# A change to a kernel

A Trainium2 kernel in Tile. Each change is traced through the code before it is run; then its result is given, and at the end why.

## The inputs

From the reference program:

~~~python
D_MODEL = 1024
BATCH = 1
SEQ = 256
DEPTH = 2
HEAD_DIM = 64
D_MIX = D_MODEL
N_HEADS_A = 4
N_HEADS_B = 4
N_HEADS_C = D_MIX // HEAD_DIM - N_HEADS_A - N_HEADS_B
ROPE_DIM = HEAD_DIM // 4
ROPE_THETA = 500000.0
MOBA_BLOCK = 256
MOBA_TOPK = 3
DSA_TOPK = 256
IDX_HEADS = 8
IDX_DIM = 64
Q_BLOCK = 128
D_FF = 2816
N_MOD = 9
RMS_EPS = 1e-6
NEG = -1e30
SPLIT_SIZES = (N_HEADS_A * HEAD_DIM, N_HEADS_A * HEAD_DIM, N_HEADS_A * HEAD_DIM,
               N_HEADS_B * HEAD_DIM, N_HEADS_B * HEAD_DIM, N_HEADS_B * HEAD_DIM,
               IDX_HEADS * IDX_DIM, IDX_DIM, IDX_HEADS,
               N_HEADS_C * HEAD_DIM, N_HEADS_C * HEAD_DIM, N_HEADS_C * HEAD_DIM)
D_IN = sum(SPLIT_SIZES)
DEPTH_2 = 4
N_MIXERS = 3
N_A = (DEPTH_2 + 2) // 3
N_B = (DEPTH_2 + 1) // 3
N_C = DEPTH_2 // 3
EPS = 1e-6
CONV_W = 4
N_MEM = 256
M_D_INNER = 2 * D_MODEL
M_HEAD_DIM = 64
M_HEADS = M_D_INNER // M_HEAD_DIM
M_GROUPS = 8
M_STATE = 128
M_IN = M_D_INNER + M_CONV_DIM + M_HEADS
def setup_inputs(seed=0):
    out = dict(first_inputs(seed))
    for name, value in second_inputs(seed + 1).items():
        if name != "x":
            out[name + "_2"] = value
    return out
def setup_inputs(seed=0):
    import zlib
    import numpy as np
    out = dict(_drawn_inputs(seed))
    spreads = {}
    factors = {'qk_g': 8.0,
     'out_g': 3.321,
     'ln_xattn_2': 8.0,
     'ln_mem_2': 8.0,
     'ln_ffn_2': 2.743,
     'm_conv_b_2': 6.522,
     'm_d_2': 4.96,
     'm_norm_w_2': 3.453,
     'h_lower_bounds_2': 8.0,
     'h_norm_w_2': 7.475,
     'g_a_log_2': 2.693,
     'g_norm_w_2': 8.0,
     'f_conv_b_2': 8.0}
    for name, (base, spread) in spreads.items():
        noise = np.random.default_rng([zlib.crc32(name.encode()), seed]).standard_normal(out[name].shape)
        drawn = base * np.exp(spread * noise) if base else spread * noise
        out[name] = __import__('jax').numpy.asarray(drawn.astype(out[name].dtype))
    for name, factor in factors.items():
        out[name] = (out[name] * factor).astype(out[name].dtype)
    return out
~~~

## The kernel

This version passes the check below. Parts that the changes do not touch are left out, as marked.

~~~python
from contextlib import ExitStack, contextmanager
import numpy as np
import concourse.bass as bass
import concourse.tile as tile
from concourse import mybir
F32 = mybir.dt.float32
F32R = mybir.dt.float32r
BF16 = mybir.dt.bfloat16
AF = mybir.ActivationFunctionType
OP = mybir.AluOpType
AX = mybir.AxisListType
PSUM = bass.MemoryType.PSUM
P = 128
T = 256
D = 1024
KC = D // P
FF = 2816
DEPTH = 2
DEPTH2 = 4
EPS = 1e-6
BIG = -1e30
COLS = [
# ... lines 23 to 28 left out
NMEM = 32
COFF, NCOL = {}, 0
# ... lines 31 to 33 left out
CONSTS = ["ident", "upper", "lstrict", "ntri", "tri64", "ctri64", "block64", "supper"]
# ... lines 35 to 56 left out
def _prepare(i):
    i = {k: np.ascontiguousarray(np.asarray(v)) for k, v in i.items()}
    def cols(a):
        return a.reshape(-1, P).T
    def pad(a):
        out = np.zeros((a.shape[0], P), a.dtype)
        out[:, : a.shape[1]] = a
        return out.T
    def pad32(a):
        out = np.zeros((a.shape[0], P), a.dtype)
        out[:, 32 : 32 + a.shape[1]] = a
        return out.T
    def up(w, order=None):
        lead, n = w.shape[:-2], w.shape[-1]
        w = w.reshape(-1, KC, P, n // P, P)
        if order is not None:
            w = w[:, :, :, order]
        nb = w.shape[3]
        w = w.reshape(-1, KC, P, nb // 2, 2 * P).transpose(0, 3, 2, 1, 4)
        return np.ascontiguousarray(w).reshape(*lead, nb // 2, P, KC * 2 * P)
    def down(w):
        lead, k = w.shape[:-2], w.shape[-2]
        w = w.reshape(-1, k // 256, 2, P, D).transpose(0, 1, 3, 2, 4)
        return np.ascontiguousarray(w).reshape(*lead, k // 256, P, 2 * D)
    def wide(w):
        lead, n = w.shape[:-2], w.shape[-1]
        w = w.reshape(-1, 2, 4, P, n).transpose(0, 1, 3, 2, 4)
        return np.ascontiguousarray(w).reshape(*lead, 2, P, 4 * n)
    def flat(w):
        lead, n = w.shape[:-2], w.shape[-1]
        w = w.reshape(-1, KC, P, n).transpose(0, 2, 1, 3)
        return np.ascontiguousarray(w).reshape(*lead, P, KC * n)
# ... lines 89 to 139 left out
def _shape_like(prepared):
    return {k: v.shape for k, v in prepared.items()}
class Normed:
    def __init__(self, net, e, sums, cols=False, out=None):
        self.net, self.e, self.sums, self.cols, self.out, self.r, self.then = net, e, sums, cols, out, None, None
    def finish(self):
        self.r = self.net.rstd(self.sums, self.cols, self.out)
        if self.then is not None:
            self.then()
class Net:
    def __init__(self, tc, a, out):
        self.tc, self.nc, self.a, self.out = tc, tc.nc, a, out
        self.es = ExitStack()
        pool = lambda name, bufs, **k: self.es.enter_context(tc.tile_pool(name=name, bufs=bufs, **k))
# ... lines 154 to 167 left out
    def phase(self, name):
        before = self.tp
        with self.tc.tile_pool(name=self.name(name), bufs=2, reuse_waits="tile") as p:
            self.tp = p
            yield
        self.tp = before
    def name(self, s):
        self.n += 1
        return f"{s}{self.n}"
    def t(self, shape, tag, dtype=F32, bufs=None, pool=None):
        pool = pool or self.tp
        k = {} if bufs is None else {"bufs": bufs}
        return pool.tile(list(shape), dtype, tag=tag, name=self.name(tag), **k)
    def bank(self, tag, bufs):
        return self.ps.tile([P, 512], F32, tag=tag, name=self.name(tag), bufs=bufs)
    def acc_bank(self):
        return self.bank("acc", 4)
    def up_bank(self):
        return self.bank("up", 2)
    def ms_bank(self):
        return self.bank("ms", 2)
    def col(self, name, k=0, w=1):
        o = COFF[name] + k
        return self.cols[:, o : o + w]
    def split(self, src, hi, lo, engine=None):
        a = self.nc.scalar.activation(hi, src, AF.Copy)
        return a, (engine or self.nc.vector).tensor_tensor(lo, src, hi.bitcast(F32), op=OP.subtract)
    def slab(self, src, n=2048):
        w = self.t([P, 2048], "w", pool=self.wp)[:, :n]
        if not self.first:
            self.nc.sync.dma_start(w, src)
        hi = self.t([P, 2048], "wh", F32R, pool=self.sp)[:, :n]
# ... lines 200 to 211 left out
    def up_slab(self, src):
        h, l = self.slab(src)
        return h.rearrange("p (k n) -> p k n", k=KC), l.rearrange("p (k n) -> p k n", k=KC)
    def down_slab(self, src):
        h, l = self.slab(src)
        return h.rearrange("p (k n) -> p k n", k=2), l.rearrange("p (k n) -> p k n", k=2)
    def mm(self, out, lhsT, rhs, start, stop):
        self.link(self.nc.tensor.matmul(out, lhsT=lhsT, rhs=rhs, start=start, stop=stop, skip_group_check=True))
    def link(self, ins):
        if self.chain:
            self.after(ins, self.linked)
        self.linked = ins
    @contextmanager
    def chained(self):
        before, self.chain = self.chain, True
        yield
        self.chain = before
    def mm3(self, out, a, b, start, stop):
        self.mm(out, a[0], b[0], start, False)
        self.mm(out, a[0], b[1], False, False)
        self.mm(out, a[1], b[0], False, stop)
    def transpose(self, out, src, n=P):
        self.link(self.nc.tensor.transpose(out, src, self.ident[:n, :n]))
    def rsqrt(self, out, src, scale):
        self.act(out, src, AF.Ln, bias=self.eps, scale=scale)
        self.act(out, out, AF.Exp, scale=-0.5)
    def newton(self, r, src, scale, n):
        nc = self.nc
        v, w = self.t([P, n], "nwv"), self.t([P, n], "nww")
        nc.vector.tensor_scalar(v, src, scale, EPS, op0=OP.mult, op1=OP.add)
        nc.vector.tensor_tensor(w, r, r, op=OP.mult)
        nc.vector.tensor_tensor(w, w, v, op=OP.mult)
        nc.vector.tensor_scalar(w, w, -0.5, 1.5, op0=OP.mult, op1=OP.add)
        nc.vector.tensor_tensor(r, r, w, op=OP.mult)
    def after(self, ins, before):
        if before is not None:
            self.tc.add_manual_dep(
                ins.ins, before.ins.name,
                mybir.DependencyInfo(mybir.DependencyClass.NoSync, mybir.DependencyReason.DATA), reason="order",
            )
        return ins
    def act(self, out, src, func, **k):
        name = "silu_and_others" if func == AF.Silu else "natural_log_exp_and_others"
        if name != self.table:
            self.loaded = self.nc.scalar.preload_act_table_set(name)
            for ins in self.used:
                self.after(self.loaded, ins)
            self.table, self.used = name, []
        self.used.append(self.after(self.nc.scalar.activation(out, src, func, **k), self.loaded))
    def silu(self, out, src, bias=0.0):
        self.act(out, src, AF.Silu, bias=bias)
    def load_cols(self):
        k = COFF["ln_mem"] + NMEM
        self.nc.sync.dma_start(self.cols[:, k:], self.a["cols"][:, k:])
    def load_first(self):
        self.cols = self.cp.tile([P, NCOL], F32, name="cols")
        k = COFF["ln_mem"] + NMEM
        self.nc.sync.dma_start(self.cols[:, :k], self.a["cols"][:, :k])
    def tables(self):
        self.x = None
        self.memr, self.memr_tile = None, self.cp.tile([P, T + 2], F32, name="memr")
        self.keys = [self.dp.tile([P, KC * T], F32, name=f"memk{i}") for i in range(DEPTH2)]
        self.values = [self.dp.tile([P, 2 * D], F32, name=f"memv{i}") for i in range(DEPTH2)]
    def load_x(self):
        self.x = self.cp.tile([P, KC, T], F32, name="xT")
        self.nc.sync.dma_start(self.x, self.a["xT"].rearrange("p (k t) -> p k t", k=KC))
    def start_consts(self):
        nc, c = self.nc, self.cp
        self.ones = c.tile([P, P], F32, name="ones")
        nc.vector.memset(self.ones, 1.0)
        self.nones = c.tile([P, P], F32, name="nones")
        nc.vector.memset(self.nones, -1.0)
        self.eps = c.tile([P, 1], F32, name="eps")
        nc.vector.memset(self.eps, EPS)
        self.one = c.tile([P, 1], F32, name="one")
        nc.vector.memset(self.one, 1.0)
        self.silu_c = None
        self.mod = c.tile([P, DEPTH, 72], F32, name="mod")
        self.modA = c.tile([P, DEPTH, 3, 8], F32, name="modA")
        self.modG = c.tile([P, DEPTH, 3, 8], F32, name="modG")
    def load_consts(self):
        nc, a, c = self.nc, self.a, self.cp
        nk = len(CONSTS) * P
        k = c.tile([P, nk + 64], F32, name="consts")
# ... lines 296 to 299 left out
        self.qkg = c.tile([P, DEPTH, 4, 64], F32, name="qkg")
        nc.sync.dma_start(self.qkg, a["qkg"].rearrange("p (l k d) -> p l k d", l=DEPTH, k=4))
        self.identb = c.tile([P, P], BF16, name="identb")
        nc.vector.tensor_copy(self.identb, self.ident)
        self.causb = c.tile([P, P], BF16, name="causb")
# ... lines 305 to 307 left out
        self.strictb = c.tile([P, P], BF16, name="strictb")
# ... lines 309 to 346 left out
    def run_side(self, n=1):
        for _ in range(n):
            if self.side:
                self.ada_slab(*self.side.pop(0))
    def need(self, l, chunk):
        while any(s[0] == l and s[1] // 4 == chunk for s in self.side):
            self.run_side()
    def mod_cols(self, l, i):
        nc = self.nc
        self.need(l, 3 * i)
        self.need(l, 3 * i + 1)
        m = self.mod[:, l].rearrange("p (i j n) -> p i j n", i=3, j=3)
        A = self.modA[:, l, i]
        nc.vector.scalar_tensor_tensor(
            A, m[:, i, 1], 1.0, self.col("norm_g", (l * 3 + i) * 8, 8), op0=OP.add, op1=OP.mult
        )
        return A, m[:, i, 0]
    def mod_gate(self, l, i, f):
        self.need(l, 3 * i + 2)
        m = self.mod[:, l].rearrange("p (i j n) -> p i j n", i=3, j=3)
        if f == 1.0:
            return m[:, i, 2]
        G = self.modG[:, l, i]
        self.nc.vector.tensor_scalar(G, m[:, i, 2], f, None, op0=OP.mult)
        return G
# ... lines 372 to 386 left out
    def sums_of(self, x):
        q = None
        for b in range(4):
            q = self.square_sums(b, x, q)
        return q
    def rstd(self, parts, cols=False, r=None):
        n = T + 2 if cols else T
        ss = self.ms_bank()[:, :n]
        for k, v in enumerate(parts):
            self.mm(ss[:, :T], self.ones, v, k == 0, k == 2)
        if cols:
            for t in range(2):
                for k, v in enumerate(parts):
                    self.mm(ss[:, T + t : T + t + 1], v[:, t * P : (t + 1) * P], self.ones[:, :1], False, k == 2)
        r = (self.t([P, T + 2], "nr", pool=self.hp) if r is None else r)[:, :n]
        self.rsqrt(r, ss, 1.0 / D)
        return r
# ... lines 404 to 419 left out
    def norm(self, gain, cols=False):
        e = [self.t([P, KC, T], "h" + k, F32R, pool=self.hp) for k in "hl"]
        return Normed(self, e, self.parts_of(self.x, gain, *e), cols)
    def norm_shift(self, gain, shift):
        nc, x = self.nc, self.x
        self.ep = self.tc.tile_pool(name=self.name("early"), bufs=1, side="right", reuse_waits="tile")
# ... lines 426 to 431 left out
        def rest():
            for n in range(KC):
                y = self.t([P, T], "hy", pool=self.hp, bufs=2)
                z = self.t([P, T], "hz")
                (nc.gpsimd if n % 3 else nc.vector).tensor_tensor(z, x[:, n], e.r, op=OP.mult)
                nc.scalar.activation(y, z, AF.Identity, bias=shift[:, n : n + 1], scale=gain[:, n : n + 1])
                self.split(y, h[0][:, n], h[1][:, n])
# ... lines 439 to 444 left out
    def early_done(self):
        self.ep.__exit__(None, None, None)
    def scale(self, out, ps, r):
        n = out.shape[1]
        self.nc.vector.tensor_tensor(
            out, ps.rearrange("p (b t) -> p b t", b=n), r[:, :T].unsqueeze(1).to_broadcast([P, n, T]), op=OP.mult
        )
    def project(self, src, n, tag, bufs=2, bank=None):
        w = self.up_slab(src)
        ps = (bank or self.up_bank)()
        self.up_pair([ps[:, :T], ps[:, T:]], w, n)
        y = self.t([P, 2, T], tag, bufs=bufs)
        self.scale(y, ps, n.r)
        return y
    def accs(self):
        b = [self.acc_bank() for _ in range(4)]
        return [b[n // 2][:, (n % 2) * T : (n % 2 + 1) * T] for n in range(8)]
    def down_step(self, acc, w, j, g, first, last, banks=range(4)):
        for n in [2 * b + k for b in banks for k in range(2)]:
            c = slice(n * P, (n + 1) * P)
            self.mm3(acc[n], (w[0][:, j, c], w[1][:, j, c]), g, first and n % 2 == 0, last)
    def down_pair(self, acc, w, g, first, last):
        for banks in [range(b, b + 1) for b in range(4)] if last else [range(4)]:
            for j in range(2):
                self.down_step(acc, w, j, g(j), first and j == 0, last and j == 1, banks)
    def up_block(self, out, w, j, h, first, last=True):
        c = slice(j * P, (j + 1) * P)
        for k in range(KC):
            self.mm3(out, (w[0][:, k, c], w[1][:, k, c]), (h[0][:, k], h[1][:, k]), first and k == 0, last and k == KC - 1)
    def up_pair(self, out, w, n):
        if n.r is not None:
            for j in range(2):
                self.up_block(out[j], w, j, n.e, j == 0 or out[0].shape[-1] > T)
            return
        for high in (True, False):
            for k in range(KC):
                for j in range(2):
                    c = slice(j * P, (j + 1) * P)
                    if high:
                        self.mm(out[j], w[0][:, k, c], n.e[0][:, k], k == 0 and (j == 0 or out[0].shape[-1] > T), False)
                        self.mm(out[j], w[1][:, k, c], n.e[0][:, k], False, False)
                    else:
                        self.mm(out[j], w[0][:, k, c], n.e[1][:, k], False, k == KC - 1)
                if not high and k == 3:
                    with self.chained():
                        n.finish()
    def split_act(self, g, tag="g"):
        hi = self.t([P, T], tag + "h", F32R)
        lo = self.t([P, T], tag + "l", F32R)
        self.split(g, hi, lo)
        return hi, lo
    def residual(self, acc, gate=None):
        for n in range(8):
            if gate is None:
                self.nc.vector.tensor_tensor(self.x[:, n], acc[n], self.x[:, n], op=OP.add)
            else:
                self.nc.vector.scalar_tensor_tensor(
                    self.x[:, n], acc[n], gate[:, n : n + 1], self.x[:, n], op0=OP.mult, op1=OP.add
                )
    def glu(self, part, down, side):
        ns = FF // 256
        prev = acc = None
        def step(s, g):
            w = self.down_slab(down[s])
            self.down_pair(acc, w, lambda j: [x[:, j * T : (j + 1) * T] for x in g], s == 0, s == ns - 1)
        for s in range(ns):
            g = self.t([P, 2, T], "g")
            part(s, g)
            gs = [self.t([P, 512], "g" + x, F32R) for x in "hl"]
            self.split(g.rearrange("p b t -> p (b t)"), *gs)
            if s == 0:
                acc = self.accs()
            else:
                step(s - 1, prev)
            prev = gs
            side(s)
        step(ns - 1, prev)
        return acc
    def swiglu(self, l, i):
        nc, a = self.nc, self.a
        h, e = self.norm_shift(*self.mod_cols(l, 2 * i))
        w1, w3 = a["w1"][l, i], a["w3"][l, i]
        def part(s, g):
            s1 = self.t([P, 2, T], "s1")
            if s == 0:
                ps = [self.acc_bank() for _ in range(4)]
                for k, x in enumerate((w1, w3)):
                    w = self.up_slab(x[0])
                    self.up_pair([b[:, : T + 2] for b in ps[2 * k : 2 * k + 2]], w, e)
                self.early_done()
                y = self.t([P, 4, T], "gsc", bufs=1)
                c = self.t([P, 4], "gsh", bufs=1)
                for j in range(4):
                    self.scale(y[:, j : j + 1], ps[j][:, :T], e.r)
                    nc.vector.tensor_copy(c[:, j : j + 1], ps[j][:, T : T + 1])
                for j in range(2):
                    self.silu(s1[:, j], y[:, j], c[:, j : j + 1])
                    nc.vector.scalar_tensor_tensor(
                        g[:, j], y[:, 2 + j], c[:, 2 + j : 3 + j], s1[:, j], op0=OP.add, op1=OP.mult
                    )
                return
            ps = []
            for x in (w1, w3):
                w = self.up_slab(x[s])
                ps.append(self.up_bank())
                self.up_block(ps[-1][:, :T], w, 0, h, True)
                self.up_block(ps[-1][:, T:], w, 1, h, False)
            ps = [x.rearrange("p (b t) -> p b t", b=2) for x in ps]
            self.silu(s1, ps[0])
            nc.vector.tensor_tensor(g, ps[1], s1, op=OP.mult)
        acc = self.glu(part, a["w2"][l, i], lambda s: self.run_side(1 + s % 2))
        self.residual(acc, self.mod_gate(l, 2 * i, 0.5))
    def proj_tokens(self, name, l, n, h):
        return self.proj_tokens_from(self.a[name][l], n, h)
    def proj_tokens_from(self, src, n, h):
        ps = [self.up_bank()[:, :n] for _ in range(2)]
        for q in range(2):
            self.wide_half(ps, src, n, h, q)
        return ps
    def wide_half(self, ps, src, n, h, q):
        w = self.slab(src[q], 4 * n)
        wh, wl = (v.rearrange("p (k n) -> p k n", k=4) for v in w)
        for t in range(2):
            c = slice(t * P, (t + 1) * P)
            for k in range(4):
                kk = 4 * q + k
                self.mm3(ps[t], (h[0][:, kk, c], h[1][:, kk, c]), (wh[:, k], wl[:, k]), kk == 0, kk == KC - 1)
    def rotate(self, q, t=None):
        nc = self.nc
        if t is not None:
            q = q.unsqueeze(1)
        z, n = q.shape[1:3]
        ro = self.rope if t is None else self.rope[:, t : t + 1]
        bc = lambda a, b: ro[:, :, a:b].unsqueeze(2).to_broadcast([P, z, n, b - a])
        u = self.t([P, 8, 16], "ropeu")[:, : z * n].rearrange("p (z n) d -> p z n d", z=z)
        v = self.t([P, 8, 16], "ropev")[:, : z * n].rearrange("p (z n) d -> p z n d", z=z)
        nc.vector.tensor_tensor(u, q[:, :, :, 0:16], bc(0, 16), op=OP.mult)
        nc.vector.tensor_tensor(v[:, :, :, 0:8], q[:, :, :, 8:16], bc(16, 24), op=OP.mult)
        nc.vector.tensor_tensor(v[:, :, :, 8:16], q[:, :, :, 0:8], bc(24, 32), op=OP.mult)
        nc.vector.tensor_tensor(q[:, :, :, 0:16], u, v, op=OP.add)
    def tok_halves(self, l, n, h, out):
        w = self.up_slab(self.a["wtok"][l, n])
        ps = self.up_bank()
        self.proj_half(ps, w, h, 0)
        yield
        self.proj_half(ps, w, h, 1)
        self.nc.scalar.activation(out, ps.rearrange("p (t n) -> p t n", t=2), AF.Copy)
    def qk_halves(self, l, n, k, h, dst):
        nc = self.nc
        q = self.t([P, 2, T], "qn")
        yield from self.tok_halves(l, n, h, q)
        sq = self.t([P, 2, T], "qsq", bufs=1)
        nc.gpsimd.tensor_tensor(sq, q, q, op=OP.mult)
        ss = self.t([P, 8], "qss")
        nc.vector.tensor_reduce(ss, sq.rearrange("p t (h d) -> p (t h) d", d=64), axis=AX.X, op=OP.add)
        r = self.t([P, 8], "qr")
        self.rsqrt(r, ss, 1.0 / 64)
        self.newton(r, ss, 1.0 / 64, 8)
        q8 = q.rearrange("p t (h d) -> p (t h) d", d=64)
        nc.vector.tensor_tensor(q8, q8, r.unsqueeze(2).to_broadcast([P, 8, 64]), op=OP.mult)
        nc.gpsimd.tensor_tensor(q8, q8, self.qkg[:, l, k].unsqueeze(1).to_broadcast([P, 8, 64]), op=OP.mult)
        self.rotate(q.rearrange("p t (h d) -> p t h d", d=64))
        yield
        tr = self.acc_bank()
        for b in range(2):
            for t in range(2):
                c = (2 * b + t) * P
                self.transpose(tr[:, c : c + P], q[:, t, b * P : (b + 1) * P])
        nc.scalar.activation(dst, tr.rearrange("p (b t) -> p b t", b=2), AF.Copy, scale=(0.125, 1.0)[k % 2])
        yield
    def index_halves(self, l, h, d):
        nc = self.nc
        qs = []
        for part in range(2):
            src, n = (self.a["wix1"][l], self.a["wix2"][l])[part], (264, 320)[part]
            ps = [(self.up_bank, self.acc_bank)[part]()[:, :n] for _ in range(2)]
            self.wide_half(ps, src, n, h, 0)
            yield
            self.wide_half(ps, src, n, h, 1)
            n = 4 + 2 * part
            for t in range(2):
                q = self.t([P, 6, 64], "qi", bufs=4)
                nc.scalar.activation(
                    q[:, 0 : 4 + part], ps[t][:, 0 : 64 * (4 + part)].rearrange("p (h d) -> p h d", d=64), AF.Copy
                )
                if part == 0:
                    nc.scalar.activation(d["wi"][:, t], ps[t][:, 256:264], AF.Copy)
                else:
                    nc.scalar.activation(q[:, 5], ps[t][:, 256:320], AF.Copy)
                self.rotate(q[:, :n], t)
                qs.append(q.rearrange("p h d -> p (h d)"))
            yield
        for part in range(2):
            trs = [self.acc_bank() for _ in range(2)]
            for t in range(2):
                for b in range(2 + part):
                    self.transpose(trs[t][:, b * P : (b + 1) * P], qs[2 * part + t][:, b * P : (b + 1) * P])
            for t in range(2):
                nc.scalar.activation(
                    d["qiT"][:, 2 * part : 2 * part + 2, t * P : (t + 1) * P],
                    trs[t][:, 0 : 2 * P].rearrange("p (b t) -> p b t", b=2), AF.Copy,
                )
                if part:
                    nc.scalar.activation(d["kiT"][:, t * P : (t + 1) * P], trs[t][:, 2 * P : 3 * P], AF.Copy)
            yield
    def select(self, d):
        nc = self.nc
        qiT, kiT, wi, bias = d["qiT"], d["kiT"], d["wi"], d["bias"]
        halves = (slice(0, 128), slice(128, 384))
        sc = self.t([P, 384], "isc", bufs=1)
        for j in range(8):
            o = 64 * (j % 2)
            lg = self.acc_bank()
            self.mm(lg[:, 0:128], qiT[o : o + 64, j // 2, 0:128], kiT[o : o + 64, 0:128], True, True)
            self.mm(lg[:, 128:384], qiT[o : o + 64, j // 2, 128:256], kiT[o : o + 64, :], False, True)
            r = self.t([P, 384], "irl")
            nc.scalar.activation(r, lg[:, 0:384], AF.Relu)
            for t, s in enumerate(halves):
                if j == 0:
                    nc.vector.tensor_scalar(sc[:, s], r[:, s], wi[:, t, j : j + 1], None, op0=OP.mult)
                else:
                    nc.vector.scalar_tensor_tensor(
                        sc[:, s], r[:, s], wi[:, t, j : j + 1], sc[:, s], op0=OP.mult, op1=OP.add
                    )
            if j in (0, 1, 3, 5, 7):
                yield
        below = lambda t, v: nc.gpsimd.affine_select(
            v, v, pattern=[[-1, v.shape[-1]]], compare_op=OP.is_ge, fill=BIG, base=t * P, channel_multiplier=1
        )
        vs, bs = ([x[:, s] for s in halves] for x in (sc, bias))
        for t in range(2):
            below(t, vs[t])
        for k in range(8):
            m8 = [self.t([P, 8], "m8", bufs=4) for _ in range(2)]
            for t in range(2):
                self.after(nc.vector.max(m8[t], vs[t]), self.urgent)
            for t in range(2):
                nc.vector.match_replace(out=vs[t], in_to_replace=m8[t], in_values=vs[t], imm_value=-3e38)
            if k in (0, 1, 3, 4, 6):
                yield
        for t in range(2):
            nc.vector.tensor_scalar(bs[t], vs[t], -2e38, BIG, op0=OP.is_gt, op1=OP.mult)
            below(t, bs[t])
        yield
    def softmax_head(self, qk, j, v, out, bias=None):
        nc = self.nc
        o = slice(64 * (j % 2), 64 * (j % 2) + 64)
        p = j // 2
        s = self.acc_bank()
        self.mm(s[:, 0:128], qk[o, p, 0:128], qk[o, 2 + p, 0:128], True, False)
        self.mm(s[:, 128:384], qk[o, p, 128:256], qk[o, 2 + p, :], False, False)
        if bias is None:
            self.mm(s[:, 0:128], self.identb, self.causb, False, True)
            self.mm(s[:, 256:384], self.identb, self.causb, False, True)
        else:
            self.mm(s[:, 0:384], self.identb, bias, False, True)
        m = self.t([P, 2], "smx")
        halves = (slice(0, 128), slice(128, 384))
        for t in range(2):
            self.urgent = nc.vector.tensor_reduce(m[:, t : t + 1], s[:, halves[t]], axis=AX.X, op=OP.max, negate=True)
        e = self.t([P, 384], "sme", bufs=3)
        l = self.t([P, 2], "sml")
        for t in range(2):
            self.act(e[:, halves[t]], s[:, halves[t]], AF.Exp, bias=m[:, t : t + 1], accum_out=l[:, t : t + 1])
        r = self.t([P, 2], "smr")
        nc.vector.reciprocal(r, l)
        for t in range(2):
            nc.scalar.activation(e[:, halves[t]], e[:, halves[t]], AF.Copy, scale=r[:, t : t + 1])
        yield
        for b in range(3):
            self.transpose(s[:, b * P : (b + 1) * P], e[:, b * P : (b + 1) * P])
        pt = self.t([P, 384], "smp")
        nc.scalar.activation(pt, s[:, 0:384], AF.Copy)
        yield
        out = out()
        self.mm(out, v[:, 0], pt[:, 0:256], True, False)
        self.mm(out[:, 128:256], v[:, 1], pt[:, 256:384], False, True)
        yield
    def stick_head(self, q, k, v, out, bank):
        nc = self.nc
        z = bank()
        self.mm(z[:, 0:256], k[:, 0:128], q, True, False)
        self.mm(z[:, 256:384], k[:, 128:256], q[:, 128:256], False, False)
        self.mm(z[:, 0:128], self.identb, self.strictb, False, True)
        self.mm(z[:, 256:384], self.identb, self.strictb, False, True)
        zz = z[:, 0:384]
        e = self.t([P, 384], "sme", bufs=3)
        nc.scalar.activation(e, zz, AF.Abs)
        self.act(e, e, AF.Exp, scale=-1.0)
        self.act(e, e, AF.Ln, bias=self.one, scale=1.0)
        sp = self.t([P, 384], "stp")
        self.urgent = nc.vector.scalar_tensor_tensor(sp, zz, 0.0, e, op0=OP.max, op1=OP.add)
        yield
        self.mm(z[:, 0:256], self.ntri, sp[:, 0:256], False, False)
        self.mm(z[:, 128:256], self.nones, sp[:, 256:384], False, False)
        self.mm(z[:, 256:384], self.ntri, sp[:, 256:384], False, True)
        a = self.t([P, 384], "smp")
        self.act(a, zz, AF.Exp)
        yield
        out = out()
        self.mm(out, v[:, 0], a[:, 0:256], True, False)
        self.mm(out[:, 128:256], v[:, 1], a[:, 256:384], False, True)
        yield
    def head_pair(self, head, l, p, oh, ol):
        nc = self.nc
        banks = []
        def out(j):
            if not j:
                banks.append(self.ms_bank())
            return banks[0][64 * j : 64 * j + 64, :T]
        x, y = (head(j, lambda j=j: out(j)) for j in range(2))
        next(x)
        yield
        next(x)
        next(y)
        yield
        next(x)
        next(y)
        yield
        next(y)
        ps, ss = banks[0][:, :T], banks[0][:, T:]
        sq = self.t([P, 2, T], "nsq", pool=self.hp, bufs=2)[:, 0]
        nc.scalar.activation(sq, ps, AF.Square)
        yield
        self.mm(ss, self.block64, sq, False, True)
        r = self.t([P, T], "rstd", pool=self.hp, bufs=2)
        self.rsqrt(r, ss, 1.0 / 64)
        y = self.t([P, T], "hy", pool=self.hp, bufs=2)
        nc.vector.scalar_tensor_tensor(y, ps, self.col("out_g", l * 8 + p), r, op0=OP.mult, op1=OP.mult)
        self.split(y, oh[:, p], ol[:, p])
        yield
    def attention(self, l):
        nc, a = self.nc, self.a
        h, e = self.norm_shift(*self.mod_cols(l, 1))
        qkc = []
        for p in range(2):
            w = self.up_slab(a["wqkc"][l, p])
            q = self.t([P, 2, T], "qkc")
            c = self.t([P, 2], "qkcs")
            ps = [self.acc_bank() for _ in range(2)]
            self.up_pair([b[:, : T + 2] for b in ps], w, e)
            for j in range(2):
                self.scale(q[:, j : j + 1], ps[j][:, :T], e.r)
                nc.vector.tensor_copy(c[:, j : j + 1], ps[j][:, T : T + 1])
                nc.gpsimd.tensor_scalar(q[:, j], q[:, j], c[:, j : j + 1], (0.125, 1.0)[j], op0=OP.add, op1=OP.mult)
            qkc.append(q)
        self.early_done()
        with self.phase("heads"):
            self.attention_heads(l, h, qkc)
    def qkc_halves(self, l, p, h, q):
        nc = self.nc
        w = self.up_slab(self.a["wqkc"][l, p])
        qk = self.up_bank()
        self.up_block(qk[:, :T], w, 0, h, True)
        yield
        self.up_block(qk[:, T:], w, 1, h, False)
        nc.scalar.activation(q[:, 0], qk[:, :T], AF.Copy, scale=0.125)
        nc.scalar.activation(q[:, 1], qk[:, T:], AF.Copy)
    def attention_heads(self, l, h, qkc):
        nc, a = self.nc, self.a
        oh = self.t([P, 8, T], "oh", F32R, bufs=1)
        ol = self.t([P, 8, T], "ol", F32R, bufs=1)
        d = {
            "qiT": self.t([P, 4, T], "qiT", bufs=1),
            "kiT": self.t([P, T], "kiT", bufs=1),
            "wi": self.t([P, 2, 8], "wi", bufs=1),
            "bias": self.t([P, 384], "selb", BF16, bufs=1),
        }
        vc = self.t([P, 2, 512], "vc", bufs=1)
        qk = [self.t([P, 4, T], "qk") for _ in range(2)]
        v = [self.t([P, 2, T], "vab") for _ in range(2)]
        qkc = qkc + [self.t([P, 2, T], "qkd") for _ in range(2)]
        def softmax(z, p):
            def head(j, out):
                hd = 2 * p + j
                return self.softmax_head(qk[z], hd, v[z][:, :, hd * 64 : hd * 64 + 64], out, d["bias"] if z else None)
            return self.head_pair(head, l, 2 * z + p, oh, ol)
        def stick(p):
            def head(j, out):
                hd, r = 2 * p + j, slice(64 * j, 64 * j + 64)
                bank = self.acc_bank if 2 * p + j < 5 else self.up_bank
                return self.stick_head(qkc[p][r, 0], qkc[p][r, 1], vc[:, :, hd * 64 : hd * 64 + 64], out, bank)
            return self.head_pair(head, l, 4 + p, oh, ol)
        def out_halves():
            acc = self.accs()
            for n, s in enumerate((2, 0, 1, 3)):
                w = self.down_slab(a["wout"][l, s])
                part = lambda j: (oh[:, 2 * s + j], ol[:, 2 * s + j])
                if n < 3:
                    for j in range(2):
                        self.down_step(acc, w, j, part(j), n + j == 0, False)
                        yield
                else:
                    yield
                    self.down_pair(acc, w, part, False, True)
            self.residual(acc, self.mod_gate(l, 1, 1.0))
        index, pick = self.index_halves(l, h, d), self.select(d)
        q8 = [self.qk_halves(l, 3 * (k // 2) + k % 2, k, h, qk[k // 2][:, 2 * (k % 2) : 2 * (k % 2) + 2]) for k in range(4)]
        tok = lambda n, out: self.tok_halves(l, n, h, out)
        c2 = [self.qkc_halves(l, p, h, qkc[p]) for p in (2, 3)]
        units = [tok(6, vc[:, :, :T]), index, index, q8[0], q8[1], tok(2, v[0]), q8[2], q8[3], tok(5, v[1])]
        units += [c2[0], tok(7, vc[:, :, T:]), c2[1]] + [out_halves()] * 4
        turns = {}
        for g, ks in (
            (index, (5, 7)),
            (stick(0), (0, 1, 2, 3, 4)),
            (stick(1), (3, 4, 5, 6, 7)),
            (q8[0], (10,)),
            (q8[1], (12,)),
            (softmax(0, 0), (13, 14, 15, 16, 17)),
            (softmax(0, 1), (15, 16, 17, 18, 19)),
            (q8[2], (16,)),
            (q8[3], (18,)),
            (softmax(1, 0), (19, 20, 21, 22, 23)),
            (softmax(1, 1), (20, 21, 22, 23, 24)),
            (stick(2), (22, 23, 24, 25, 26)),
            (stick(3), (24, 25, 26, 27, 28)),
            (pick, range(8, 19)),
        ):
            for k in ks:
                turns.setdefault(k, []).append(g)
        self.pieces, self.share = 4, 1
        with self.chained():
            for k in range(32):
                next(units[k // 2], None)
                for g in turns.get(k, []):
                    next(g, None)
                if k % 6 == 5:
                    self.run_side()
        self.pieces, self.share = 2, 0
    def mem_load(self):
        m = self.t([P, KC, T], "mem", bufs=1)
        src = self.a["memT"].rearrange("p (k t) -> p k t", k=KC)
        for k in range(0, KC, 2):
            self.nc.sync.dma_start(m[:, k : k + 2], src[:, k : k + 2])
        return m
    def kv(self, i, m=None):
        nc, a = self.nc, self.a
        e = [self.t([P, KC, T], "m" + k, F32R, bufs=b) for k, b in (("h", 2), ("l", 1))]
        m = self.mem_load() if m is None else m
        n = Normed(self, e, self.parts_of(m, self.col("ln_mem", 8 * i, 8), *e, self.memr is None), True, self.memr_tile)
        n.r = self.memr
        for s in range(4):
            w = self.up_slab(a["xk"][i, s])
            ps = self.up_bank()
            self.up_pair([ps[:, :T], ps[:, T:]], w, n)
            self.memr = r = n.r
            k = self.t([P, 2, T], "kvo")
            self.scale(k, ps, r)
            nc.sync.dma_start(self.keys[i][:, s * 512 : (s + 1) * 512], k.rearrange("p b t -> p (b t)"))
            yield
        for s in range(4):
            ps = self.up_bank()
            self.proj_pair(ps, self.up_slab(a["xv"][i, s]), e)
            v = self.t([P, 2, T], "kvo")
            for t in range(2):
                nc.scalar.activation(v[:, t], ps[:, t * T : (t + 1) * T], AF.Copy, scale=r[:, T + t : T + t + 1])
            nc.sync.dma_start(self.values[i].rearrange("p (t d) -> p t d", t=2)[:, :, s * T : (s + 1) * T], v)
            yield
    def proj_pair(self, ps, w, h):
        for t in range(2):
            self.proj_half(ps, w, h, t)
    def proj_half(self, ps, w, h, t):
        c = slice(t * P, (t + 1) * P)
        for k in range(KC):
            self.mm3(
                ps[:, t * T : (t + 1) * T], (h[0][:, k, c], h[1][:, k, c]), (w[0][:, k], w[1][:, k]),
                t == 0 and k == 0, k == KC - 1,
            )
    def cross(self, i):
        nc, a = self.nc, self.a
        kT = self.t([P, KC, T], "kT", bufs=1)
        v = self.t([P, 2, D], "vm", bufs=1)
        nc.sync.dma_start(kT, self.keys[i].rearrange("p (k t) -> p k t", k=KC))
        nc.sync.dma_start(v, self.values[i].rearrange("p (t d) -> p t d", t=2))
        n = self.norm(self.col("ln_xattn", 8 * i, 8))
        oh = self.t([P, 8, T], "xoh", F32R, bufs=1)
        ol = self.t([P, 8, T], "xol", F32R, bufs=1)
        self.pieces = 4
        with self.chained():
            heads = [self.cross_head(hd, kT, v, n, a["xq"][i, hd], oh, ol) for hd in range(4)]
            def go(*hs):
                for h in hs:
                    next(heads[h], None)
            go(0, 0, 1, 1, 0, 2, 2, 0, 1, 3, 0, 3, 1, 2)
            acc = self.accs()
            w = [self.down_slab(a["xo"][i, s]) for s in range(2)]
            def down(s, j):
                self.down_step(acc, w[s], j, (oh[:, 2 * s + j], ol[:, 2 * s + j]), s == 0 and j == 0, False)
            down(0, 0)
            go(1)
            down(0, 1)
            go(2, 3)
            down(1, 0)
            go(2)
            down(1, 1)
            go(3)
            w.append(self.down_slab(a["xo"][i, 2]))
            down(2, 0)
            go(3)
            down(2, 1)
            w = self.down_slab(a["xo"][i, 3])
            self.down_pair(acc, w, lambda j: (oh[:, 6 + j], ol[:, 6 + j]), False, True)
            self.residual(acc)
        self.pieces = 2
    def cross_head(self, hd, kT, v, n, src, oh, ol):
        nc = self.nc
        kv = []
        for x, tag in ((kT[:, 2 * hd : 2 * hd + 2], "xk"), (v[:, :, hd * T : (hd + 1) * T], "xv")):
            hi, lo = (self.t([P, 2, T], tag + k, F32R) for k in "hl")
            nc.scalar.activation(hi, x, AF.Copy)
            nc.gpsimd.tensor_tensor(lo, x, hi.bitcast(F32), op=OP.subtract)
            kv.append((hi, lo))
        (kh, kl), (vh, vl) = kv
        w = self.up_slab(src)
        ps = self.up_bank()
        if n.r is None:
            self.up_pair([ps[:, :T], ps[:, T:]], w, n)
            yield
        else:
            self.up_block(ps[:, :T], w, 0, n.e, True)
            yield
            self.up_block(ps[:, T:], w, 1, n.e, False)
        q = self.t([P, 2, T], "xq")
        self.scale(q, ps, n.r)
        qh, ql = (self.t([P, 2, T], "xq" + k, F32R) for k in "hl")
        self.split(q, qh, ql)
        yield
        bank = (self.acc_bank if hd < 2 else self.up_bank)()
        s = bank.rearrange("p (t m) -> p t m", t=2)
        for t in range(2):
            c = slice(t * P, (t + 1) * P)
            for b in range(2):
                self.mm3(
                    s[:, t], (qh[:, b, c], ql[:, b, c]), (kh[:, b], kl[:, b]),
                    t == 0 and b == 0, b == 1,
                )
        m = self.t([P, 2], "smx")
        nc.vector.tensor_reduce(m, s, axis=AX.X, op=OP.max)
        nm = self.t([P, 2], "snm")
        nc.vector.tensor_scalar(nm, m, -0.0625, None, op0=OP.mult)
        e = self.t([P, 2, T], "xe")
        l = self.t([P, 2], "sml")
        for t in range(2):
            self.act(e[:, t], s[:, t], AF.Exp, bias=nm[:, t : t + 1], scale=0.0625, accum_out=l[:, t : t + 1])
        r = self.t([P, 2], "smr")
        nc.vector.reciprocal(r, l)
        nc.vector.tensor_tensor(e, e, r.unsqueeze(2).to_broadcast([P, 2, T]), op=OP.mult)
        yield
        for mb in range(2):
            for t in range(2):
                k = (2 * mb + t) * P
                self.transpose(bank[:, k : k + P], e[:, t, mb * P : (mb + 1) * P])
        ph, pl = (self.t([P, 2, T], "xp" + k, F32R) for k in "hl")
        self.split(bank.rearrange("p (m t) -> p m t", m=2), ph, pl)
        yield
        o = self.ms_bank()
        for b in range(2):
            c = slice(b * P, (b + 1) * P)
            for mb in range(2):
                self.mm3(
                    o[:, b * T : (b + 1) * T], (vh[:, mb, c], vl[:, mb, c]), (ph[:, mb], pl[:, mb]),
                    b == 0 and mb == 0, mb == 1,
                )
        k = slice(2 * hd, 2 * hd + 2)
        self.split(o.rearrange("p (b t) -> p b t", b=2), oh[:, k], ol[:, k])
    def softplus(self, out, v, bias, n, tag):
        nc = self.nc
        e = self.t([P, T], tag)[:n]
        nc.scalar.activation(out, v, AF.Identity, bias=bias)
        nc.scalar.activation(e, out, AF.Abs)
        self.act(e, e, AF.Exp, scale=-1.0)
        self.act(e, e, AF.Ln, bias=self.one[:n])
        nc.vector.scalar_tensor_tensor(out, out, 0.0, e, op0=OP.max, op1=OP.add)
    def mamba(self, i):
        nc, a, ia = self.nc, self.a, i // 3
        n = self.norm(self.col("ln_mix", 8 * i, 8))
        d = {
            "dt": self.t([P, 2, 64], "mdk", bufs=1),
            "ns": self.t([P, 2, 32], "mns", bufs=1),
            "sums": self.dp.tile([32, T], F32, name=self.name("mad")),
            "yh": self.t([P, 16, T], "myh", F32R, bufs=1),
            "yl": self.t([P, 16, T], "myl", F32R, bufs=1),
        }
        self.pieces, self.share = 4, 1
        with self.chained():
            groups = [self.mamba_group(ia, g, n, d) for g in range(8)]
            steps = self.mamba_steps(ia, n, d)
            turns = {0: [steps], 3: [steps], 4: [steps]}
            for g in range(8):
                for k in (7, 8, 10, 11, 14):
                    turns.setdefault(6 * g + k, []).append(groups[g])
            acc = w = None
            for k in range(64):
                if k < 48:
                    next(groups[k // 6])
                else:
                    s, j = divmod(k - 48, 2)
                    part = lambda j: (d["yh"][:, 2 * s + j], d["yl"][:, 2 * s + j])
                    if k == 48:
                        acc = self.accs()
                    if j == 0:
                        w = self.down_slab(a["mout"][ia, s])
                    if s < 7:
                        self.down_step(acc, w, j, part(j), k == 48, False)
                    elif j:
                        self.down_pair(acc, w, part, False, True)
                for g in turns.get(k, []):
                    next(g, None)
            self.residual(acc)
        self.pieces, self.share = 2, 0
    def mamba_steps(self, ia, n, d):
        nc, a = self.nc, self.a
        w = self.slab(a["mdt"][ia], KC * P)
        w = [v.rearrange("p (k n) -> p k n", k=KC) for v in w]
        ps = self.up_bank()[:, :T]
        self.up_block(ps, w, 0, n.e, True)
        dd = self.t([64, T], "mdd", bufs=1)
# ... lines 1063 to 1088 left out
    def out_proj(self, w, gh, gl, n, gate=None):
        acc = self.accs()
        for s in range(n):
            ws = self.down_slab(w[s])
            self.down_pair(acc, ws, lambda j: (gh[:, 2 * s + j], gl[:, 2 * s + j]), s == 0, s == n - 1)
        self.residual(acc, gate)
# ... lines 1095 to 1368 left out
    def gdn(self, i):
        nc, a = self.nc, self.a
        h = self.norm(self.col("ln_mix", 8 * i, 8))
        d = {
# ... lines 1373 to 1377 left out
            "rec": self.dp.tile([8, P, 8, P], F32, name="grec"),
# ... lines 1379 to 1685 left out
    def conv(self, ps, name, k0, width, nblk, blk, out, bias=None):
        nc = self.nc
        w = lambda j: self.col(name, k0 + j * nblk + blk)
        if bias is None:
            nc.scalar.activation(out, ps, AF.Copy, scale=w(width - 1))
        else:
            nc.scalar.activation(out, ps, AF.Identity, bias=bias, scale=w(width - 1))
        for j in range(1, width):
            nc.vector.scalar_tensor_tensor(
                out[:, j:], ps[:, : T - j], w(width - 1 - j), out[:, j:], op0=OP.mult, op1=OP.add
            )
# ... lines 1697 to 1699 left out
        def part(s, g):
            gate = self.project(a["fg"][i, s], n, "fgs")
            up = self.project(a["fu"][i, s], n, "fus")
            s1 = self.t([P, 2, T], "s1")
            for j in range(2):
                blk = 2 * s + j
                self.conv(gate[:, j], "f_conv_w", i * 66, 3, 22, blk, s1[:, j], self.col("f_conv_b", i * 22 + blk))
            self.silu(s1, s1)
            self.nc.vector.tensor_tensor(g, up, s1, op=OP.mult)
        kv = self.kv(i + 1) if more else iter(())
        def side(s):
            if s >= 2:
                next(kv, None)
# ... lines 1713 to 1726 left out
    def store(self, y):
        self.nc.sync.dma_start(self.out.rearrange("p (k t) -> p k t", k=KC), y)
    def run(self, stages):
        nc = self.nc
        mem = ("mem",) in stages
        first = [s for s in stages if s[0] in ("ada", "ffn", "att")]
        second = [s for s in stages if s not in first]
        self.tables()
        def kv(n):
            self.load_first()
            m = self.mem_load() if mem else None
            for i in range(n if mem else 0):
                yield from self.kv(i, m)
            yield
        if not first:
            with self.phase("start"):
                self.start(kv(1))
        if first:
            with self.tc.tile_pool(name="ada", bufs=1) as self.ap:
# ... lines 1746 to 1768 left out
STAGES = [("ada", l, g) for l in range(DEPTH) for g in range(5)]
STAGES += [s for l in range(DEPTH) for s in (("ffn", l, 0), ("att", l), ("ffn", l, 1))]
STAGES += [("mem",)] + [s for i in range(DEPTH2) for s in (("mix", i), ("xa", i), ("cf", i))] + [("final",)]
def kernel(**inputs):
# ... lines 1773 to 1776 left out
    aps = {
        k: nc.dram_tensor(k, v.shape, mybir.dt.from_np(v.dtype), kind="ExternalInput").ap() for k, v in arrays.items()
    }
    out = nc.dram_tensor("out_0_dram", (P, KC * T), F32, kind="ExternalOutput").ap()
# ... lines 1781 to 1786 left out
~~~

## The check

Each version is built for the chip and then run in the instruction-level simulator with its race detector on. The run must end, and the outputs must be finite and agree with the reference within bounds. A version can fail by a data race, a semaphore race, a deadlock, NaN or inf, wrong values, a read of memory that it has not written, or a refusal by the build. The simulator fills memory that was never written with NaN and refuses most reads of bytes that still belong to an earlier tile. Tile gives a tile its slot at its first write; tiles of one tag take their slots in the order in which the code first writes them, while other ready work may be reordered; a deadlock over slots is found when the kernel is built.

## Change 1, to the kernel above

~~~diff
--- before.py
+++ after.py
@@ -680,7 +680,7 @@
                 self.after(nc.vector.max(m8[t], vs[t]), self.urgent)
             for t in range(2):
                 nc.vector.match_replace(out=vs[t], in_to_replace=m8[t], in_values=vs[t], imm_value=-3e38)
-            if k in (0, 1, 3, 4, 6):
+            if k in (0, 2, 4, 5, 6):
                 yield
         for t in range(2):
             nc.vector.tensor_scalar(bs[t], vs[t], -2e38, BIG, op0=OP.is_gt, op1=OP.mult)
@@ -745,7 +745,7 @@
         self.mm(out, v[:, 0], a[:, 0:256], True, False)
         self.mm(out[:, 128:256], v[:, 1], a[:, 256:384], False, True)
         yield
-    def head_pair(self, head, l, p, oh, ol):
+    def head_pair(self, head, l, p, oh, ol, wait):
         nc = self.nc
         banks = []
         def out(j):
@@ -755,8 +755,13 @@
         x, y = (head(j, lambda j=j: out(j)) for j in range(2))
         next(x)
         yield
-        next(x)
-        next(y)
+        if wait:
+            next(y)
+            yield
+            next(x)
+        else:
+            next(x)
+            next(y)
         yield
         next(x)
         next(y)
@@ -818,13 +823,13 @@
             def head(j, out):
                 hd = 2 * p + j
                 return self.softmax_head(qk[z], hd, v[z][:, :, hd * 64 : hd * 64 + 64], out, d["bias"] if z else None)
-            return self.head_pair(head, l, 2 * z + p, oh, ol)
+            return self.head_pair(head, l, 2 * z + p, oh, ol, not z)
         def stick(p):
             def head(j, out):
                 hd, r = 2 * p + j, slice(64 * j, 64 * j + 64)
                 bank = self.acc_bank if 2 * p + j < 5 else self.up_bank
                 return self.stick_head(qkc[p][r, 0], qkc[p][r, 1], vc[:, :, hd * 64 : hd * 64 + 64], out, bank)
-            return self.head_pair(head, l, 4 + p, oh, ol)
+            return self.head_pair(head, l, 4 + p, oh, ol, False)
         def out_halves():
             acc = self.accs()
             for n, s in enumerate((2, 0, 1, 3)):
@@ -846,17 +851,17 @@
         units += [c2[0], tok(7, vc[:, :, T:]), c2[1]] + [out_halves()] * 4
         turns = {}
         for g, ks in (
-            (index, (5, 7)),
+            (index, (6, 7)),
             (stick(0), (0, 1, 2, 3, 4)),
             (stick(1), (3, 4, 5, 6, 7)),
             (q8[0], (10,)),
             (q8[1], (12,)),
-            (softmax(0, 0), (13, 14, 15, 16, 17)),
-            (softmax(0, 1), (15, 16, 17, 18, 19)),
+            (softmax(0, 0), range(13, 19)),
+            (softmax(0, 1), range(15, 21)),
             (q8[2], (16,)),
             (q8[3], (18,)),
-            (softmax(1, 0), (19, 20, 21, 22, 23)),
-            (softmax(1, 1), (20, 21, 22, 23, 24)),
+            (softmax(1, 0), range(19, 24)),
+            (softmax(1, 1), range(20, 25)),
             (stick(2), (22, 23, 24, 25, 26)),
             (stick(3), (24, 25, 26, 27, 28)),
             (pick, range(8, 19)),
~~~

### Trace

1. The diff, hunk by hunk.
 - `select`: the inner yields move from k in (0, 1, 3, 4, 6) to (0, 2, 4, 5, 6). This touches the cut points of the top-k loop, tags `m8` and `isc`, and the `self.urgent` edges.
 - `head_pair` gains a `wait` argument. With it, step 2 is `next(y)` alone and step 3 is `next(x)` alone. This touches acc banks, the ms bank, and tags `sme`, `smp`, `smx`, `sml`, `smr`.
 - `softmax` passes `not z`, so it is True for z = 0. `stick` passes False.
 - `turns`: `index` moves from (5, 7) to (6, 7). softmax(0,0) becomes 13..18 and softmax(0,1) 15..20. The two z = 1 entries are the same numbers written as ranges.

2. `select` yields. The j loop yields at 0, 1, 3, 5, 7, which is five. The k loop yields five times under either set, and the final yield makes eleven. `(pick, range(8, 19))` gives eleven calls.
 - Call 6 (k=13) runs iteration 0, call 7 runs 1 and 2, call 8 runs 3 and 4, call 9 runs 5, call 10 runs 6, and call 11 (k=18) runs 7 and then writes `bs[t]`.
 - All eight iterations run in the same order, so the 64 picks are unchanged. `bias` is first read by softmax(1,0) at k=19, one turn after its write.
 - Tag `m8` has four slots. Each iteration takes two, and both are dead after that iteration's `match_replace`. Two iterations in one piece still recycle through finished readers.

3. Can `self.after(nc.vector.max(...), self.urgent)` point forward and close a cycle? `urgent` is always an instruction already traced. At k=13 softmax(0,0) stands before `pick` in the list, so it is the reduce just issued. At k=17 it is the reduce from k=16, since step 3 of softmax(0,1) only transposes. Every edge goes to earlier code, so these edges alone form no cycle.

4. The generator counts in `head_pair` with `wait`. Step 1 is x scores, 2 is y scores, 3 is x transposes, 4 is x output and y transposes, 5 is y output and Square, and 6 is the block64 matmul, rsqrt and split.
 - x gets three `next` calls and y gets three. `softmax_head` has three yields, so no StopIteration escapes.
 - Six steps are needed. range(13, 19) and range(15, 21) each supply six. The z = 1 heads and the sticks take the False branch with five steps, and their entries supply five.

5. `banks[0]`: who fills it before y asks? `out(0)` runs at x's third call in step 4 and appends. `out(1)` runs in step 5 and reads `banks[0]`.
 - x starts its group on partitions 0-63 and y on 64-127, which are different quadrants.
 - The block64 matmul into columns T: has start False, and it comes in step 6 after both starts. The Trainium skill's PSUM page has a start clear the bits of the whole bank on the quadrants written, so these columns are overwritten. The order is as it was.

6. Acc banks (four), now that `s` of x is held a turn longer.
 - k=13: s1. k=14: s1, s2.
 - k=15: x transposes and the `pt` copy end s1, then softmax(0,1) takes s3. Live are s2 and s3.
 - k=16: (0,0) step 4 ends s2, (0,1) step 2 takes s4, then `q8[2]` takes one `tr` and copies it out. The peak is three.
 - k=17: s3 ends. k=18: s4 ends, then `q8[3]` takes its `tr`.
 - k=19: (1,0) takes one. k=20: (1,0) step 2 frees x and takes y, and (1,1) takes one, as before.
 
 `pick` takes no bank after k=12. Each bank's last reader follows PE instructions earlier in the chain than the next demand for its slot.

7. Does `accs()` at k=24 find four acc banks whose ends lie earlier? softmax(1,1) frees y's bank at its third step, k=22. Head 4 of stick(2) takes acc at k=22 and its last reader is in step 2, k=23; heads 5 and up use `up_bank`. None of these turns moved.

8. Ms banks (two). (0,0) holds one from k=16 to k=18. At k=18 it stands first in the list and finishes, then (0,1) takes one until k=20. (1,0) takes one at k=21 and (1,1) at k=22, where two are live; (1,0) ends at 23, and stick(2) takes one at 24 after (1,1)'s last step.
 - `run_side` at k=17 sees one held ms bank. Before, (0,0) had finished and (0,1) held one, so the count is equal. `ada_slab` is left out and is not guessed at.

9. SBUF tags. `sme` has three slots: x0 lives 13–15, y0 14–16, x1 15–17, y1 16–18.
 - At k=15 the transposes of x0 precede x1's first write, so two are live. At k=16 y0 ends before y1 begins.
 - `smp` has two slots: 15–16, 16–17, 17–18, 18–19. In step 4 x's output matmul reads its `pt` before y writes the next, and even without that there are two slots.
 - `smx`, `sml` and `smr` are consumed within one step. `nsq` is taken at 17 and 19, `rstd` and `hy` at 18 and 20, so rotation stays behind earlier readers.

10. `index` at (6, 7). Units give its calls 1 to 4 at k=2..5. Call 5 (part 0 transposes) now comes at k=6 and call 6 (part 1) at k=7.
 - Tag `qi` has four slots for exactly four tiles and no other printed user, so holding them a turn longer blocks nothing.
 - `qiT` and `kiT` are complete at k=7, ahead of `pick` at k=8.
 - Acc at k=6: two `trs`, while stick(1) step 4 takes none; its last score bank ended in step 3 at k=5. At k=7 two again.
 - At k=5 `run_side` now precedes call 5. The two acc banks of part 1 were already copied out by the unit at k=5.

11. Operand readiness for the later softmax(0,*). `q8[0]` and `q8[1]` write `qk[0]` at k=10 and 12, and `v[0]` is written at k=11, all before k=13. Tag `qn` keeps its turns: `q8[2]` 13–16, `q8[3]` 15–18.
 - The output side: `out_halves` reads oh[0], oh[1] at k=26 and 27, and softmax(0,*) finish at 18 and 20. oh[2], oh[3] end by k=24 and are read at 28.

12. Other callers of the changed signature: the printed ones are `softmax` and `stick`, both updated. No printed call lacks `wait`.
 - Adjacent PE instructions: y's scores at step 2 use rows 64-127 and go to their own acc bank, so no two row tiles share a bank.
 - No instruction or operand is new; only the trace order moves.

13. Weighing. No fault was found. The riskiest access is softmax(0,1)'s score tile and bank taken at k=15 and 16 while (0,0) is still open. The list order, with (0,0) stepping first and releasing through `nc.scalar.activation(pt, s[:, 0:384], AF.Copy)`, closes it at three of four banks and two of three `sme` slots. The remaining risk is the unseen `ada_slab` at k=5 and 17. The forecast is that the version passes.

Verdict before the run: it passes the check (chance of passing: 94 in 100).

### Result

The version passed the check.

## Why change 1 passed

A near version read memory that it had not written, or went out of bounds:

~~~text
RuntimeError: Attempt to read data for sbuf tensor selb409_4090 (id: 365) accessed memory that's potentially conflicting with
  - ml101_1190 (line 180, 
~~~

From that version to this one:

~~~diff
--- before.py
+++ after.py
@@ -681,5 +681,5 @@
             for t in range(2):
                 nc.vector.match_replace(out=vs[t], in_to_replace=m8[t], in_values=vs[t], imm_value=-3e38)
-            if k in (0, 1, 3, 4, 6):
+            if k in (0, 2, 4, 5, 6):
                 yield
         for t in range(2):
@@ -746,5 +746,5 @@
         self.mm(out[:, 128:256], v[:, 1], a[:, 256:384], False, True)
         yield
-    def head_pair(self, head, l, p, oh, ol):
+    def head_pair(self, head, l, p, oh, ol, wait):
         nc = self.nc
         banks = []
@@ -756,6 +756,11 @@
         next(x)
         yield
-        next(x)
-        next(y)
+        if wait:
+            next(y)
+            yield
+            next(x)
+        else:
+            next(x)
+            next(y)
         yield
         next(x)
@@ -819,5 +824,5 @@
                 hd = 2 * p + j
                 return self.softmax_head(qk[z], hd, v[z][:, :, hd * 64 : hd * 64 + 64], out, d["bias"] if z else None)
-            return self.head_pair(head, l, 2 * z + p, oh, ol)
+            return self.head_pair(head, l, 2 * z + p, oh, ol, not z)
         def stick(p):
             def head(j, out):
@@ -825,5 +830,5 @@
                 bank = self.acc_bank if 2 * p + j < 5 else self.up_bank
                 return self.stick_head(qkc[p][r, 0], qkc[p][r, 1], vc[:, :, hd * 64 : hd * 64 + 64], out, bank)
-            return self.head_pair(head, l, 4 + p, oh, ol)
+            return self.head_pair(head, l, 4 + p, oh, ol, False)
         def out_halves():
             acc = self.accs()
@@ -847,18 +852,18 @@
         turns = {}
         for g, ks in (
-            (index, (6, 8)),
+            (index, (6, 7)),
             (stick(0), (0, 1, 2, 3, 4)),
             (stick(1), (3, 4, 5, 6, 7)),
             (q8[0], (10,)),
             (q8[1], (12,)),
-            (softmax(0, 0), (13, 14, 15, 16, 17)),
-            (softmax(0, 1), (15, 16, 17, 18, 19)),
+            (softmax(0, 0), range(13, 19)),
+            (softmax(0, 1), range(15, 21)),
             (q8[2], (16,)),
             (q8[3], (18,)),
-            (softmax(1, 0), (19, 20, 21, 22, 23)),
-            (softmax(1, 1), (20, 21, 22, 23, 24)),
+            (softmax(1, 0), range(19, 24)),
+            (softmax(1, 1), range(20, 25)),
             (stick(2), (22, 23, 24, 25, 26)),
             (stick(3), (24, 25, 26, 27, 28)),
-            (pick, range(9, 20)),
+            (pick, range(8, 19)),
         ):
             for k in ks:
~~~

The easiest thing to break is the hand-over of `bias`. `select` writes it only in its eleventh piece, at `nc.vector.tensor_scalar(bs[t], vs[t], -2e38, BIG, ...)`. The first head of softmax(1,0) reads it at `self.mm(s[:, 0:384], self.identb, bias, False, True)` on turn 19. The line that keeps this right is `(pick, range(8, 19))`: eleven calls, the last on turn 18. The new yield set (0, 2, 4, 5, 6) still has five members, so `select` keeps eleven pieces (5 + 5 + 1).

The near version had `(pick, range(9, 20))`. Its eleventh call fell on turn 19, where the list places softmax(1,0) before `pick`, so the matmul reading `selb` was traced before any write of it. Its message names a read of `selb409_4090` over bytes conflicting with `ml101_1190`, a tile of another tag; these are likely bytes that `selb` had not yet taken over.

The rule, a tile gets its slot at its first write and an earlier read finds another tile's bytes, comes from the check's text and the message. Starting `pick` on turn 8 also requires `index` to have filled `qiT` and `kiT`; `(index, (6, 7))` does that a turn ahead. The near version's (6, 8) would also do it, since `index` stands first in the list and so runs before `pick` on turn 8.

The trace in hindsight. The forecast was right. Step 2 decided it: eleven pieces, `bias` written on turn 18, "first read by softmax(1,0) at k=19". Step 10 closed the other end, with `qiT` and `kiT` complete at turn 7.

One detail is off: step 11 has oh[2] and oh[3] read at 28, but `out_halves` reads oh[2] on turn 28 and oh[3] on turn 29, which only widens the margin. The recount agrees for the three `next` calls per head, the peak of three acc banks at turn 16, the ms spans 16–18 and 18–20, and the `sme` lifetimes.

Step 13 ranks the softmax(0,1) bank as the riskiest access; the near run shows that the hand-over of `bias`, which here has a margin of one turn, is one that can fail.

Steps 8 and 13 leave `ada_slab` open because it is left out. The pass settles that doubt for the build and simulator only; the chip was not run.

To carry over. When a turn table for generators is shifted, count each generator's yields against its turns, and check that the piece writing a shared tile comes before its first reader, by turn and, on an equal turn, by list order.
